# A change to a kernel

A Trainium2 kernel in Tile. Each change is traced through the code before it is run; then its result is given, and at the end why.

## The inputs

From the reference program:

~~~python
D_MODEL = 2048
BATCH = 1
SEQ = 512
DEPTH = 1
D_MIX = D_MODEL
NSA_HEADS = 16
NSA_KV_GROUPS = 4
NSA_REP = NSA_HEADS // NSA_KV_GROUPS
HEAD_DIM = 64
NSA_WIDTH = NSA_HEADS * HEAD_DIM
GMLP_WIDTH = D_MIX - NSA_WIDTH
GMLP_GROUPS = 8
GMLP_GROUP_DIM = GMLP_WIDTH // GMLP_GROUPS
GMLP_CHUNK = 128
CMP_BLOCK = 32
CMP_STRIDE = 16
CMP_HIDDEN = 256
SEL_BLOCK = 64
SEL_TOPK = 16
WINDOW = 512
Q_BLOCK = 128
N_BRANCH = 3
Q_COLS = NSA_WIDTH
KV_COLS = NSA_KV_GROUPS * HEAD_DIM
GATE_COLS = NSA_HEADS * N_BRANCH
IN_COLS = Q_COLS + 6 * KV_COLS + GATE_COLS + 2 * GMLP_WIDTH
D_FF = 5632
CONV_WIDTH = 3
NORM_EPS = 1e-6
LN_EPS = 1e-5
NEG_BIG = -1e30
SEL_BIG = 1e9
kernel_name = "hybrid_nsa_gmlp_convffn"
_drawn_inputs = setup_inputs
def setup_inputs(seed: int = 0) -> dict:
    key = jax.random.key(seed)
    ks = jax.random.split(key, 18)
    f32 = jnp.float32
    nrm = lambda k, shape, s: jax.random.normal(k, shape, f32) * s
    return {
        "x": nrm(ks[0], (BATCH, SEQ, D_MODEL), 1.0),
        "attn_norm_w": 1.0 + nrm(ks[1], (D_MODEL,), 0.02),
        "w_in": nrm(ks[2], (D_MODEL, IN_COLS), D_MODEL ** -0.5),
        "q_norm_w": 1.0 + nrm(ks[3], (HEAD_DIM,), 0.02),
        "k_norm_w": 1.0 + nrm(ks[4], (N_BRANCH, HEAD_DIM), 0.02),
        "cmp_pos": nrm(ks[5], (2, CMP_BLOCK, HEAD_DIM), 0.1),
        "cmp_w1": nrm(ks[6], (2, CMP_BLOCK * HEAD_DIM, CMP_HIDDEN), (CMP_BLOCK * HEAD_DIM) ** -0.5),
        "cmp_w2": nrm(ks[7], (2, CMP_HIDDEN, HEAD_DIM), CMP_HIDDEN ** -0.5),
        "gmlp_ln_w": 1.0 + nrm(ks[8], (GMLP_WIDTH,), 0.02),
        "gmlp_ln_b": nrm(ks[9], (GMLP_WIDTH,), 0.02),
        "spatial_w": nrm(ks[10], (GMLP_GROUPS, GMLP_CHUNK, GMLP_CHUNK), 0.5 * GMLP_CHUNK ** -0.5),
        "spatial_b": 1.0 + nrm(ks[11], (GMLP_GROUPS, GMLP_CHUNK), 0.1),
        "w_out": nrm(ks[12], (D_MIX, D_MODEL), D_MIX ** -0.5),
        "ffn_norm_w": 1.0 + nrm(ks[13], (D_MODEL,), 0.02),
        "w_up": nrm(ks[14], (D_MODEL, 2 * D_FF), D_MODEL ** -0.5),
        "conv_w": nrm(ks[15], (CONV_WIDTH, 2 * D_FF), CONV_WIDTH ** -0.5),
        "conv_b": nrm(ks[16], (2 * D_FF,), 0.02),
        "w_down": nrm(ks[17], (D_FF, D_MODEL), D_FF ** -0.5),
    }
def setup_inputs(seed=0):
    import zlib
    import numpy as np
    out = dict(_drawn_inputs(seed))
    spreads = {}
    factors = {'attn_norm_w': 4.316,
     'q_norm_w': 8.0,
     'k_norm_w': 8.0,
     'gmlp_ln_w': 8.0,
     'gmlp_ln_b': 8.0,
     'ffn_norm_w': 4.065,
     'conv_b': 4.262}
    for name, (base, spread) in spreads.items():
        noise = np.random.default_rng([zlib.crc32(name.encode()), seed]).standard_normal(out[name].shape)
        drawn = base * np.exp(spread * noise) if base else spread * noise
        out[name] = jnp.asarray(drawn.astype(out[name].dtype))
    for name, factor in factors.items():
        out[name] = (out[name] * factor).astype(out[name].dtype)
    return out
~~~

## The kernel

This version passes the check below. Parts that the changes do not touch are left out, as marked.

~~~python
from contextlib import ExitStack
import numpy as np
import concourse.bass as bass
import concourse.tile as tile
from concourse import mybir
from concourse.masks import make_identity
from concourse._compat import with_exitstack
F32 = mybir.dt.float32
F32R = mybir.dt.float32r
I32 = mybir.dt.int32
AF = mybir.ActivationFunctionType
ALU = mybir.AluOpType
PSUM = bass.MemoryType.PSUM
DRAM = bass.MemoryType.DRAM
P = 128
T = 512
D = 2048
KT = D // P
NH, NG, R, DH = 16, 4, 4, 64
NCMP, CS, CB = 31, 16, 32
FF = 5632
FT = FF // P
NEG = -1e34
FLOOR = -1e31
SLOPES = np.power(2.0, -8.0 * np.arange(1, NH + 1) / NH).astype(np.float32)
S1, S2, S3 = 368, 320, 384
FILL = (1, 4, 2, 1)
CHUNKS = (12, 12, 10, 10)
@with_exitstack
def layer(ctx: ExitStack, tc: tile.TileContext, xT, xtok, anw, fnw, w_kc, w_zv, w_zu, w_s1, w_s2, w_s3,
          w_q, cw1, cw2, cpos, qnw, knw, lnw, lnb, spw, spb, woa, wob, wu, wd, cv, dtab, ctab, out):
    nc = tc.nc
    V, A, G, TE = nc.vector, nc.scalar, nc.gpsimd, nc.tensor
    def pool(name, bufs=1, side=None, **kw):
        return tc.tile_pool(name=name, bufs=bufs, side=side, reuse_waits="tile", **kw)
    const = ctx.enter_context(pool("const"))
    ctx_b = ExitStack()
    ctx_g = ExitStack()
    acst = ctx_b.enter_context(pool("acst", side="right"))
    ident = const.tile([P, P], F32, name="ident")
    make_identity(nc, ident)
    ones = const.tile([P, 1], F32, name="ones")
    V.memset(ones, 1.0)
    anw_s = acst.tile([P, KT], F32, name="anw_s")
    nc.sync.dma_start(anw_s, anw)
    warm = const.tile([P, 1], F32, name="warm")
    A.activation(warm, ones, AF.Gelu_apprx_tanh)
    fnw_s = const.tile([P, KT], F32, name="fnw_s")
    G.dma_start(fnw_s, fnw)
    cv_s = const.tile([P, 2 * FT, 4], F32, name="cv_s")
    G.dma_start(cv_s, cv)
    qnw_s = acst.tile([P, NH, DH], F32, name="qnw_s")
# ... lines 53 to 55 left out
    dist = acst.tile([P, T], F32, name="dist")
    G.dma_start(dist, dtab)
    cdist = acst.tile([P, 4, 32], F32, name="cdist")
    G.dma_start(cdist, ctab)
    knw_s = acst.tile([P, 3, DH], F32, name="knw_s")
    for i in range(3):
        G.dma_start(knw_s[:, i], knw[i:i + 1].to_broadcast([P, DH]))
    cpos_s = acst.tile([P, 2, 16], F32, name="cpos_s")
    G.dma_start(cpos_s, cpos)
    gates = acst.tile([P, 4, 48], F32, name="gates")
    rstd = const.tile([P, 4], F32, name="rstd")
    rrow = const.tile([P, T], F32, name="rrow")
    small = ctx.enter_context(pool("small", 2))
    def rsqrt(dst, x):
        n = x.free_size() if hasattr(x, "free_size") else x.shape[-1]
        t = small.tile([P, 32], F32, tag="nt", name="nt")[:, :n]
        ti = small.tile([P, 32], I32, tag="nti", name="nti")[:, :n]
        y = small.tile([P, 32], F32, tag="ny", name="ny")[:, :n]
        V.tensor_scalar(ti, x.bitcast(I32), 1, None, op0=ALU.logical_shift_right)
        V.tensor_scalar(y.bitcast(I32), ti, -1.0, float(0x5F3759DF), op0=ALU.mult, op1=ALU.add)
        for i in range(3):
            V.tensor_tensor(t, x, y, op=ALU.mult)
            V.tensor_tensor(t, t, y, op=ALU.mult)
            V.tensor_scalar(t, t, -0.5, 1.5, op0=ALU.mult, op1=ALU.add)
            V.tensor_tensor(y if i < 2 else dst, y, t, op=ALU.mult)
    def mean_rsqrt(dst, ss, n, eps):
        m = small.tile([P, 32], F32, tag="nm", name="nm")[:, :ss.shape[-1]]
        V.tensor_scalar(m, ss, 1.0 / n, eps, op0=ALU.mult, op1=ALU.add)
        rsqrt(dst, m)
    wraw = ctx.enter_context(pool("wraw", 3))
    wsp = ctx.enter_context(pool("wsp", 3))
    chunks = []
    for j in range(8):
# ... lines 89 to 121 left out
    def load_next(parts=1):
        if len(raws) < len(chunks):
            ap, n = chunks[len(raws)]
            t = wraw.tile([P, 1024], F32, tag="wraw", name="wraw")[:, :n]
            for i in range(parts):
                s = slice(n * i // parts, n * (i + 1) // parts)
                nc.sync.dma_start(t[:, s], ap[:, s])
            raws.append((t, n))
    def split_part(t, n, hi, lo, j, parts, eng):
        s = slice(n * j // parts, n * (j + 1) // parts)
        A.copy(hi[:, s], t[:, s])
        eng.tensor_tensor(lo[:, s], t[:, s], hi[:, s].bitcast(F32), op=ALU.subtract)
    def split_next(parts=0):
        i = len(splits)
        if i < len(chunks):
# ... lines 137 to 139 left out
            hi = wsp.tile([P, 1024], F32R, tag="whi", name="whi")[:, :n]
            lo = wsp.tile([P, 1024], F32R, tag="wlo", name="wlo")[:, :n]
            if not parts:
                parts = 2 if i == 0 else 1
                for j in range(parts):
                    split_part(t, n, hi, lo, j, parts, V)
            splits.append((hi, lo))
            return t, n, hi, lo
    def next_w():
        i = st["i"]
        st["i"] += 1
        while len(splits) < min(i + 2, len(chunks)):
            split_next()
        return splits[i]
    pend = []
    def later(n, fn, *a):
        pend.append([n, fn, a])
    def tick():
        for e in list(pend):
            e[0] -= 1
            if e[0] <= 0:
                pend.remove(e)
                e[1](*e[2])
    def mm3(o, ah, al, bh, bl, start, stop):
        TE.matmul(o, ah, bh, start=start, stop=False)
        TE.matmul(o, ah, bl, start=False, stop=False)
        TE.matmul(o, al, bh, start=False, stop=stop)
    def panel_fm(banks, hs, nk, hook=None):
        for j in range(nk // 2):
            hi, lo = next_w()
            for c in range(4):
                for k in range(2):
                    kt = 2 * j + k
                    w = slice(k * 512 + c * 128, k * 512 + c * 128 + 128)
                    mm3(banks[c], hi[:, w], lo[:, w], hs[kt][0], hs[kt][1], kt == 0, kt == nk - 1)
            if hook:
                hook(j)
            tick()
    def panel_tm(banks, hs, n, hook=None):
        for j in range(8):
            hi, lo = next_w()
            for t in range(4):
                s = slice(t * 128, t * 128 + 128)
                for k in range(2):
                    kt = 2 * j + k
                    w = slice(k * n, k * n + n)
                    o = banks[t][:, :n]
                    TE.matmul(o, hs[kt][0][:, s], hi[:, w], start=kt == 0, stop=False)
                    TE.matmul(o, hs[kt][0][:, s], lo[:, w], start=False, stop=False)
                    TE.matmul(o, hs[kt][1][:, s], hi[:, w], start=False, stop=kt == 15)
            if hook:
                hook(j)
            tick()
    def split(dh, dl, x, eng=None):
        A.copy(dh, x)
        (eng or V).tensor_tensor(dl, x, dh.bitcast(F32), op=ALU.subtract)
    KC = [acst.tile([P, P], F32R, name=f"kc{i}") for i in range(2)]
    VC = acst.tile([32, NG, P], F32R, name="vc")
    dram = ctx.enter_context(pool("dram", space=DRAM))
    QD = [dram.tile([P, R * T], F32R, name=f"qd{g}") for g in range(NG)]
    KD = [dram.tile([P, NG, 4, 2, P], F32R, name=f"kd{i}") for i in range(2)]
    VD = [dram.tile([P, 1024], F32R, name=f"vd{g}") for g in range(NG)]
    AD = [dram.tile([P, 4, 4, P], F32R, name=f"ad{g}") for g in range(NG)]
    with pool("h") as hp, \
            pool("pan", space=PSUM) as pan, \
            pool("mis", 4, space=PSUM) as mis:
        def newpanel():
            return [pan.tile([P, T], F32, tag=f"pb{i}", name=f"pb{i}") for i in range(4)]
        def row_bcast():
            b = pan.tile([P, T], F32, tag="pb0", name="rowb")
            for t in range(4):
                TE.transpose(b[:, t * 128:(t + 1) * 128], rstd[:, t:t + 1].to_broadcast([P, P]), ident)
            A.copy(rrow, b)
        H = []
        for k in range(KT):
            H.append((hp.tile([P, T], F32R, name=f"hh{k}"), hp.tile([P, T], F32R, name=f"hl{k}")))
        gm = ExitStack()
        gm1 = gm.enter_context(pool("gm1"))
        v_s = gm1.tile([P, 4, 1024], F32, name="v_s")
        vsum = gm1.tile([P, 2, 4], F32, name="vsum")
        with pool("cmp") as cp, pool("xin", 3) as xin:
            banks = [mis.tile([P, T], F32, tag="misc", name=f"kv{i}") for i in range(4)]
            ssq = cp.tile([P, 4, 2], F32, name="ssq")
            def load_x(j):
                x2 = xin.tile([P, 2, T], F32, tag="x2", name="x2")
                for k in range(2):
                    nc.sync.dma_start(x2[:, k], xT[j, :, k * T:(k + 1) * T])
                    if j == 0 and k == 0:
                        load_next(2)
                if j == 0:
                    load_next()
                for k in range(2):
                    kt = 2 * j + k
                    A.activation(H[kt][0], x2[:, k], AF.Copy, scale=anw_s[:, kt:kt + 1])
                    V.scalar_tensor_tensor(H[kt][1], x2[:, k], anw_s[:, kt:kt + 1], H[kt][0].bitcast(F32),
                                           op0=ALU.mult, op1=ALU.subtract)
            def sumsq(i):
                t, hf = divmod(i, 2)
                xt = xin.tile([P, 1024], F32, tag="x2", name="xt")
                G.dma_start(xt, xtok[t * 128:(t + 1) * 128, hf * 1024:(hf + 1) * 1024])
                A.activation(xt, xt, AF.Square, accum_out=ssq[:, t, hf:hf + 1])
            load_x(0)
            load_x(1)
            def hook(j):
                if j + 2 < 8:
                    load_x(j + 2)
                if j == 0:
                    sumsq(7)
                if j < 7:
                    sumsq(j)
                if j == 7:
                    s4 = small.tile([P, 4], F32, name="s4")
                    V.tensor_tensor(s4, ssq[:, :, 0], ssq[:, :, 1], op=ALU.add)
                    mean_rsqrt(rstd, s4, D, 1e-6)
                    later(1, row_bcast)
            panel_fm(banks, H, KT, hook)
            BLK = [None, None]
            z = cp.tile([P, 16 * NG], F32, name="z")
            V.memset(z, 0.0)
            def blocks(v, banks):
                bh = cp.tile([P, 16, NG, 32], F32R, tag="bh", name="bh", bufs=2)
                bl = cp.tile([P, 16, NG, 32], F32R, tag="bl", name="bl", bufs=2)
                for b in (bh, bl):
                    V.tensor_copy(b[:, :, :, 31], z.rearrange("p (a b) -> p a b", a=16))
                for f in range(2):
                    raw = cp.tile([P, T], F32, tag="raw", name="raw", bufs=2)
                    V.tensor_tensor(raw, banks[2 * v + f], rrow, op=ALU.mult)
                    for gp in range(2):
                        g = 2 * f + gp
                        rg = cp.tile([P, T], F32, tag="rg", name="rg", bufs=2)
# ... lines 270 to 273 left out
                        bt = cp.tile([P, 2, 8, 31], F32, tag="bt", name="bt")
                        for i in range(2):
                            V.tensor_tensor(bt[:, i], rv[:, :, i:i + NCMP, 0],
                                            cpos_s[:, v, 8 * i:8 * i + 8].rearrange("p (l o) -> p l o", o=1)
                                            .to_broadcast([P, 8, NCMP]), op=ALU.add)
                        bt = bt.rearrange("p i l n -> p (i l) n")
                        A.copy(bh[:, :, g, :31], bt)
                        V.tensor_tensor(bl[:, :, g, :31], bt, bh[:, :, g, :31].bitcast(F32), op=ALU.subtract)
                BLK[v] = bh, bl
            for v in range(2):
                later(1 + v, blocks, v, banks)
            def compress(v):
                bh, bl = BLK[v]
                o = mis.tile([P, T], F32, tag="misc", name="co")[:, :256]
                for j in range(4):
                    hi, lo = next_w()
                    for k in range(4):
                        l2 = 4 * j + k
                        w = slice(k * 256, k * 256 + 256)
                        ah = bh[:, l2].rearrange("p g n -> p (g n)")
                        al = bl[:, l2].rearrange("p g n -> p (g n)")
                        TE.matmul(o, ah, hi[:, w], start=l2 == 0, stop=False)
                        TE.matmul(o, ah, lo[:, w], start=False, stop=False)
                        TE.matmul(o, al, hi[:, w], start=False, stop=l2 == 15)
                ge = cp.tile([P, 256], F32, tag="ge", name="ge", bufs=2)
                A.activation(ge, o, AF.Gelu_apprx_tanh)
                w2 = cp.tile([P, 2, DH], F32, tag="w2", name="w2")
                G.dma_start(w2, cw2[v].rearrange("p (k d) -> p k d", k=2))
                w2h = cp.tile([P, 2, DH], F32R, tag="w2h", name="w2h", bufs=2)
                w2l = cp.tile([P, 2, DH], F32R, tag="w2l", name="w2l", bufs=2)
                split(w2h, w2l, w2)
                later(1, compress2, v, ge, w2h, w2l)
            def compress2(v, ge, w2h, w2l):
                tb = mis.tile([P, T], F32, tag="misc", name="ct")
                for k in range(2):
                    TE.transpose(tb[:, k * 128:(k + 1) * 128], ge[:, k * 128:(k + 1) * 128], ident)
                gh = cp.tile([P, 256], F32R, tag="gh", name="gh")
                gl = cp.tile([P, 256], F32R, tag="gl", name="gl")
                split(gh, gl, tb[:, :256])
                later(1, compress3, v, gh, gl, w2h, w2l)
            def compress3(v, gh, gl, w2h, w2l):
                o2 = mis.tile([P, T], F32, tag="misc", name="co2")[:, :DH]
                for k in range(2):
                    s = slice(k * 128, k * 128 + 128)
                    TE.matmul(o2, gh[:, s], w2h[:, k], start=k == 0, stop=False)
                    TE.matmul(o2, gh[:, s], w2l[:, k], start=False, stop=False)
                    TE.matmul(o2, gl[:, s], w2h[:, k], start=False, stop=k == 1)
                if v == 0:
                    cs = small.tile([P, 1], F32, name="cs")
                    sq = cp.tile([P, DH], F32, tag="sq", name="sq")
                    A.activation(sq, o2, AF.Square, accum_out=cs)
                    cr = small.tile([P, 1], F32, name="cr")
                    mean_rsqrt(cr, cs, DH, 1e-6)
                    kd = cp.tile([P, 2, DH], F32, tag="kd", name="kd")
                    for i in range(2):
                        V.scalar_tensor_tensor(kd[:, i], o2, cr, knw_s[:, 0], op0=ALU.mult, op1=ALU.mult)
                    later(1, compress4, kd)
                else:
                    vt = cp.tile([P, P], F32R, tag="vt", name="vt")
                    split(vt[:, :DH], vt[:, DH:], o2)
                    for g in range(NG):
                        A.copy(VC[:, g], vt[g * 32:(g + 1) * 32].bitcast(F32))
            def compress4(kd):
                tk = mis.tile([P, T], F32, tag="misc", name="ctk")[:, :P]
                TE.transpose(tk, kd.rearrange("p a d -> p (a d)"), ident)
                split(KC[0], KC[1], tk)
            for p in range(2):
                banks = newpanel()
                panel_tm(banks, H, 512, lambda j: compress(p) if j == (5, 1)[p] else None)
                for t in range(4):
                    A.activation(v_s[:, t, p * 512:(p + 1) * 512], banks[t], AF.Gelu_apprx_tanh,
                                 scale=rstd[:, t:t + 1], accum_out=vsum[:, p, t:t + 1])
        bp = ctx_g.enter_context(pool("b", side="right"))
        BB = [[bp.tile([P, T], F32R, name=f"bb{f}_{i}") for i in range(2)] for f in range(8)]
        with pool("ln") as gp:
            lnw_s = gp.tile([P, 1024], F32, name="lnw_s")
            G.dma_start(lnw_s, lnw.to_broadcast([P, 1024]))
            lnb_s = gp.tile([P, 1024], F32, name="lnb_s")
            G.dma_start(lnb_s, lnb.to_broadcast([P, 1024]))
            mu = gp.tile([P, 4], F32, name="mu")
            nmu = gp.tile([P, 4], F32, name="nmu")
            vss = gp.tile([P, 4], F32, name="vss")
            vr = gp.tile([P, 4], F32, name="vr")
            V.tensor_tensor(mu, vsum[:, 0], vsum[:, 1], op=ALU.add)
            V.tensor_scalar(nmu, mu, -1.0 / 1024, None, op0=ALU.mult)
            V.tensor_scalar(mu, mu, 1.0 / 1024, None, op0=ALU.mult)
            for t in range(4):
                jk = gp.tile([P, 1024], F32, tag="jk", name="jk")
                A.activation(jk, v_s[:, t], AF.Square, bias=nmu[:, t:t + 1], accum_out=vss[:, t:t + 1])
            mean_rsqrt(vr, vss, 1024, 1e-5)
            for t in range(4):
                V.tensor_scalar(v_s[:, t], v_s[:, t], mu[:, t:t + 1], vr[:, t:t + 1], op0=ALU.subtract,
                                op1=ALU.mult)
                V.tensor_tensor(v_s[:, t], v_s[:, t], lnw_s, op=ALU.mult)
                V.tensor_tensor(v_s[:, t], v_s[:, t], lnb_s, op=ALU.add)
        with pool("gm2") as gp:
            spb_s = gp.tile([P, 8, P], F32, name="spb_s")
            G.dma_start(spb_s.rearrange("p g t -> p (g t)"), spb.to_broadcast([P, 1024]))
            wth = gp.tile([P, 8, P], F32R, name="wth")
            wtl = gp.tile([P, 8, P], F32R, name="wtl")
            for i in range(2):
                gs = slice(4 * i, 4 * i + 4)
                wt = gp.tile([P, 4, P], F32, tag="wt", name="wt")
# ... lines 377 to 380 left out
            vmix = gp.tile([P, 8, T], F32, name="vmix")
            def mix(g):
                vh = gp.tile([P, 4, P], F32R, tag="vh", name="vh", bufs=2)
                vl = gp.tile([P, 4, P], F32R, tag="vl", name="vl", bufs=2)
                split(vh, vl, v_s[:, :, g * 128:(g + 1) * 128])
                o = mis.tile([P, T], F32, tag="misc", name="mo")
                for n in range(4):
                    mm3(o[:, n * 128:(n + 1) * 128], vh[:, n], vl[:, n], wth[:, g], wtl[:, g], True, True)
                V.tensor_tensor(vmix[:, g].rearrange("p (n t) -> p n t", n=4), o.rearrange("p (n t) -> p n t", n=4),
                                spb_s[:, g:g + 1].to_broadcast([P, 4, P]), op=ALU.add)
            for p in range(2):
                banks = newpanel()
                def hook(j):
                    if p == 0 and j >= 4:
                        mix(2 * (j - 4))
                        mix(2 * (j - 4) + 1)
                panel_fm(banks, H, KT, hook)
                for c in range(4):
                    f = 4 * p + c
                    u = gp.tile([P, T], F32, tag="u", name="u", bufs=2)
# ... lines 401 to 405 left out
        def heads_norm(y, n, w):
            x, sq = y[:, :, 1], y[:, :, 0]
            ss = small.tile([P, 32], F32, tag="hss", name="hss")[:, :n]
            V.tensor_tensor(sq, x, x, op=ALU.mult)
            V.tensor_reduce(ss, sq, axis=mybir.AxisListType.X, op=ALU.add)
            r = small.tile([P, 32], F32, tag="hr", name="hr")[:, :n]
            mean_rsqrt(r, ss, DH, 1e-6)
            V.tensor_tensor(x, x, r.rearrange("p (n o) -> p n o", o=1).to_broadcast([P, n, DH]), op=ALU.mult)
            V.tensor_tensor(x, x, w, op=ALU.mult)
        def evac(tk, banks, n):
            ys = []
            for t in range(4):
                y = tk.tile([P, n, 2, DH], F32, tag="y", name="y", bufs=4)
                A.activation(y[:, :, 1], banks[t][:, :n * DH].rearrange("p (h d) -> p h d", d=DH), AF.Copy,
                             scale=rstd[:, t:t + 1])
                ys.append(y)
            return ys
        with pool("tokq") as tk:
            QT = [tk.tile([P, 4, T], F32R, name=f"qt{g}") for g in range(NG)]
            def queries(q, t, p):
                heads_norm(q, 8, qnw_s[:, p * 8:p * 8 + 8])
                A.copy(q[:, :, 0].bitcast(F32R), q[:, :, 1])
                V.tensor_tensor(q[:, :, 1], q[:, :, 1], q[:, :, 0], op=ALU.subtract)
            def queries_t(q, t, p):
                for gl in range(2):
                    o = mis.tile([P, T], F32, tag="misc", name="qo")
                    for r in range(R):
                        TE.transpose(o[:, r * 128:(r + 1) * 128], q[:, gl * 4 + r].rearrange("p a d -> p (a d)"),
                                     ident)
                    dst = QT[2 * p + gl][:, :, t * 128:(t + 1) * 128]
                    ov = o.rearrange("p (r c) -> p r c", r=R)
                    if gl:
                        A.copy(dst, ov)
                    else:
                        V.tensor_copy(dst, ov)
            def qsave(g):
                nc.sync.dma_start(QD[g].bitcast(F32), QT[g].rearrange("p r t -> p (r t)").bitcast(F32))
            for p in range(2):
                banks = newpanel()
                panel_tm(banks, H, 512)
                for t, y in enumerate(evac(tk, banks, 8)):
                    later(t + 1, queries, y, t, p)
                    later(t + 3, queries_t, y, t, p)
                for i in range(2):
                    later(7 + i, qsave, 2 * p + i)
            banks = newpanel()
            panel_tm(banks, H, S1)
        grp0 = ctx_g.enter_context(pool("grp0", side="right"))
        def group_tiles(pl):
            return (pl.tile([P, R, T], F32R, tag="qt", name="qt"),
                    [pl.tile([P, 4, 2, P], F32R, tag=f"k{i}", name=f"k{i}") for i in range(2)],
                    pl.tile([P, 4, 2, P], F32R, tag="vt", name="vt"))
        def load_q(g, t):
            G.dma_start(t[0].rearrange("p r t -> p (r t)"), QD[g])
        def load_k(g, t):
            for i in range(2):
                G.dma_start(t[1][i], KD[i][:, g])
        def load_v(g, t):
            G.dma_start(t[2].rearrange("p k b c -> p (k b c)"), VD[g])
        first = group_tiles(grp0)
        with pool("tok") as tk:
            VT = tk.tile([P, NG, 4, 2, P], F32R, name="vt")
            def vsplit(t, src, g0, n, br):
                dst = VT[:, g0:g0 + n, t, br]
                s = src.rearrange("p (g d) -> p g d", d=DH)
                A.activation(dst[:, :, :DH], s, AF.Copy, scale=rstd[:, t:t + 1])
                V.scalar_tensor_tensor(dst[:, :, DH:], s, rstd[:, t:t + 1], dst[:, :, :DH].bitcast(F32),
                                       op0=ALU.mult, op1=ALU.subtract)
            def keys(kd, t, br):
                heads_norm(kd, NG, knw_s[:, 1 + br:2 + br].to_broadcast([P, NG, DH]))
                A.copy(kd[:, :, 0], kd[:, :, 1])
            def keys_t(kd, t, br):
                o = mis.tile([P, T], F32, tag="misc", name="ko")
                for g in range(NG):
                    TE.transpose(o[:, g * 128:(g + 1) * 128], kd[:, g].rearrange("p a d -> p (a d)"), ident)
                kh, kl = [tk.tile([P, NG, P], F32R, tag=f"ks{i}", name=f"ks{i}", bufs=2) for i in range(2)]
                split(kh, kl, o.rearrange("p (g c) -> p g c", g=NG))
                G.dma_start(KD[0][:, :, t, br], kh)
                G.dma_start(KD[1][:, :, t, br], kl)
            for t, y in enumerate(evac(tk, banks, NG)):
                later(t + 1, keys, y, t, 0)
                later(t + 3, keys_t, y, t, 0)
            for t in range(4):
                A.activation(gates[:, t], banks[t][:, 256:304], AF.Copy, scale=rstd[:, t:t + 1])
                vsplit(t, banks[t][:, 304:368], 0, 1, 0)
            A.activation(gates, gates, AF.Tanh, scale=0.5)
            V.tensor_scalar(gates, gates, 0.5, 0.5, op0=ALU.mult, op1=ALU.add)
            banks = newpanel()
            panel_tm(banks, H, S2)
            for t, y in enumerate(evac(tk, banks, NG)):
                later(t + 1, keys, y, t, 1)
                later(t + 3, keys_t, y, t, 1)
            later(7, load_q, 0, first)
            later(7, load_k, 0, first)
            for t in range(4):
                vsplit(t, banks[t][:, 256:320], 1, 1, 0)
            banks = newpanel()
            panel_tm(banks, H, S3)
            for t in range(4):
                vsplit(t, banks[t][:, 0:128], 2, 2, 0)
                vsplit(t, banks[t][:, 128:384], 0, 4, 1)
            for g in range(NG):
                G.dma_start(VD[g], VT[:, g].rearrange("p k b c -> p (k b c)"))
                if g == 0:
                    load_v(0, first)
    res_p = ctx.enter_context(pool("res"))
    X1 = [res_p.tile([P, T], F32, name=f"x1_{f}") for f in range(KT)]
    with pool("att") as ap, pool("ps_s", 3, space=PSUM) as pss, pool("ps_t", 3, space=PSUM) as pst, \
            pool("ps_o", 1, space=PSUM) as pso, pool("ps_f", 1, space=PSUM) as psf:
        def load_group(g):
            t = group_tiles(ap if g % 2 else grp0)
            load_q(g, t)
            load_k(g, t)
            load_v(g, t)
            return t
        class Unit:
            def __init__(self, g, qb, grp):
                self.g, self.qb, self.grp = g, qb, grp
                self.nk = (qb + 1) * 128
                self.qs = slice(qb * 128, qb * 128 + 128)
            def start(self):
                qt = self.grp[0]
                self.mx = ap.tile([P, R, 4], F32, tag="mx", name="mx", bufs=2)
                self.sm = ap.tile([P, 3, R], F32, tag="sm", name="sm", bufs=2)
                self.mc = ap.tile([P, R], F32, tag="mc", name="mc", bufs=2)
                self.ps = ps = pss.tile([P, T], F32, tag="s", name="pc")[:, :128]
                for r in range(R):
                    for i in range(2):
                        TE.matmul(ps[:, r * 32:(r + 1) * 32], qt[:, r, self.qs], KC[i][:, g * 32:(g + 1) * 32],
                                  start=i == 0, stop=i == 1)
            def soft_c(self):
                g, qb, ps = self.g, self.qb, self.ps
                self.pc = pc = ap.tile([P, R, 32], F32, tag="pcs", name="pcs", bufs=2)
                for r in range(R):
                    V.tensor_tensor_reduce(out=pc[:, r], in0=ps[:, r * 32:(r + 1) * 32], in1=cdist[:, qb],
                                           scale=-float(SLOPES[g * 4 + r]), scalar=-FLOOR, op0=ALU.add, op1=ALU.min,
                                           accum_out=self.mc[:, r:r + 1])
                V.tensor_tensor(pc, self.mc.rearrange("p (r o) -> p r o", o=1).to_broadcast([P, R, 32]), pc,
                                op=ALU.subtract)
                A.activation(pc, pc, AF.Exp)
                V.tensor_reduce(self.sm[:, 0], pc, axis=mybir.AxisListType.X, op=ALU.add)
                self.pb = [ap.tile([P, R, T], F32, tag="pb", name="pb", bufs=4)[:, :, :self.nk] for _ in range(2)]
            def scores(self, r):
                qt, kt, vt = self.grp
                qb = self.qb
                self.s = []
                for b in range((qb + 2) // 2):
                    k0, k1 = 2 * b, min(2 * b + 2, qb + 1)
                    n = k1 - k0
                    s = pss.tile([P, T], F32, tag="s", name="s")[:, :n * 256]
                    for i in range(2):
                        TE.matmul(s, qt[:, r, self.qs], kt[i][:, k0:k1].rearrange("p k b c -> p (k b c)"),
                                  start=i == 0, stop=i == 1)
                    self.s.append(s.rearrange("p (k r c) -> p k r c", r=2, c=128))
            def soft(self, r):
                qb, pb = self.qb, self.pb
                nb = len(self.s)
                mx = self.mx[:, r]
                for b, sv in enumerate(self.s):
                    k0, k1 = 2 * b, min(2 * b + 2, qb + 1)
                    n = k1 - k0
                    c0 = T - self.nk + k0 * 128
                    for br in range(2):
                        V.tensor_tensor_reduce(
                            out=pb[br][:, r, k0 * 128:k1 * 128].rearrange("p (k c) -> p k c", c=128),
                            in0=sv[:, :, br], in1=dist[:, c0:c0 + n * 128].rearrange("p (k c) -> p k c", c=128),
                            scale=-float(SLOPES[self.g * 4 + r]), scalar=mx[:, 2 + br:3 + br] if b else 3e38,
                            op0=ALU.add, op1=ALU.min,
                            accum_out=mx[:, br:br + 1] if b == nb - 1 else mx[:, 2 + br:3 + br])
            def exp(self, r):
                pb, mx = self.pb, self.mx[:, r]
                for br in range(2):
                    A.activation(pb[br][:, r], pb[br][:, r], AF.Exp, bias=mx[:, br:br + 1], scale=-1.0,
                                 accum_out=self.sm[:, 1 + br, r:r + 1])
            def norm(self):
                g, qb, sm, pc = self.g, self.qb, self.sm, self.pc
# ... lines 582 to 587 left out
                for k in range(qb + 1):
                    for br in range(2):
                        t = self.pb[br][:, :, k * 128:(k + 1) * 128]
                        G.tensor_tensor(t, t, sm[:, 1 + br].rearrange("p (r o) -> p r o", o=1).to_broadcast([P, R, P]),
                                        op=ALU.mult)
                self.todo = [(32, [pc[:, r] for r in range(R)], VC[:, g])]
                for k in range(qb + 1):
                    for br in range(2):
                        self.todo.append((P, [self.pb[br][:, r, k * 128:(k + 1) * 128] for r in range(R)],
                                          self.grp[2][:, k, br]))
            def part(self, i):
                c = {3: (0, 1, 2, 3, 3), 5: (0, 1, 3, 4, 5), 7: (0, 1, 3, 5, 7), 9: (0, 1, 4, 7, 9)}[len(self.todo)]
                return range(c[i], c[i + 1])
            def flip(self, i):
                rows, srcs, vw = self.todo[i]
                pt = pst.tile([P, T], F32, tag="pt", name="pt")
                for r in range(R):
                    TE.transpose(pt[:rows, r * 128:(r + 1) * 128], srcs[r], ident)
                ph = ap.tile([P, T], F32R, tag="ph", name="ph", bufs=3)
                pl = ap.tile([P, T], F32R, tag="pl", name="pl", bufs=3)
                split(ph[:rows], pl[:rows], pt[:rows])
                self.todo[i] = rows, ph, pl, vw
            def values(self, i):
                rows, ph, pl, vw = self.todo[i]
                if i == 0:
                    self.o = pso.tile([P, T], F32, tag="o", name="o")
                TE.matmul(self.o, vw, ph[:rows], start=i == 0, stop=False)
                TE.matmul(self.o, vw, pl[:rows], start=False, stop=i == len(self.todo) - 1)
            def fold1(self):
                self.fo = ap.tile([P, T], F32, tag="fo", name="fo")
                A.copy(self.fo[64:128], self.o[64:128])
            def fold2(self):
                self.af = af = ap.tile([P, 2, P], F32, tag="af", name="af")
                ov = self.o.rearrange("p (f r c) -> p f r c", f=2, r=2)
                fv = self.fo.rearrange("p (f r c) -> p f r c", f=2, r=2)
                for r in range(2):
                    V.tensor_tensor(af[r * 64:(r + 1) * 64], ov[0:64, :, r], fv[64:128, :, r], op=ALU.add)
            def fold3(self):
                at = ap.tile([P, 4, P], F32R, tag="at", name="at", bufs=1)
                split(at[:, 0:2], at[:, 2:4], self.af)
                nc.sync.dma_start(AD[self.g][:, :, self.qb].bitcast(F32), at.bitcast(F32))
        def filler():
            for f in range(KT):
                nc.sync.dma_start(X1[f], xT[f // 2, :, (f % 2) * T:(f % 2 + 1) * T])
                bank = psf.tile([P, T], F32, tag="f", name="f")
                hi, lo = splits[st["i"]]
                st["i"] += 1
                nxt = split_next(2)
                for k in range(8):
                    if k in (1, 4):
                        split_part(*nxt, k // 4, 2, V if f == KT - 1 else G)
                    w = slice(k * 128, k * 128 + 128)
                    mm3(bank, hi[:, w], lo[:, w], BB[k][0], BB[k][1], k == 0, k == 7)
                    yield (X1[f], bank) if k == 7 else None
        fill = filler()
        def add(x):
            if x:
                V.tensor_tensor(x[0], x[1], x[0], op=ALU.add)
        def slot(u, r, n):
            cur = unit(u)
            old, part = (unit(u - 2), 3) if r == 0 else (unit(u - 1), r - 1)
            items = list(old.part(part)) if old else []
            for i in items[:2] if r != 1 else ():
                old.flip(i)
            done = unit(u - 2)
            if r == 1 and done:
                done.fold1()
            if cur:
                if r == 0:
                    cur.start()
                cur.scores(r)
            last = (cur, r - 1) if r else (unit(u - 1), 3)
            if last[0]:
                last[0].exp(last[1])
            x = None
            for _ in range(n):
                add(x)
                x = next(fill, None)
            if cur:
                if r == 0:
                    cur.soft_c()
                cur.soft(r)
            add(x)
            if r == 0 and unit(u - 1):
                unit(u - 1).norm()
# ... lines 673 to 676 left out
            if r == 1 and old:
                old.flip(0)
                return
            for i in items[2:]:
                old.flip(i)
# ... lines 682 to 685 left out
        def unit(u):
            return U[u] if 0 <= u < len(U) else None
        units = [(g, qb) for g in range(NG) for qb in range(4)]
        grps = [first] + [None] * 3
        U = []
        while len(splits) < st["i"] + 1:
            split_next()
        with tc.manual_schedule(engines={mybir.EngineType.SP, mybir.EngineType.PE, mybir.EngineType.DVE, mybir.EngineType.Activation}):
            for _ in range(8):
                add(next(fill))
            for u in range(len(units) + 2):
                if u < len(units):
                    g, qb = units[u]
                    U.append(Unit(g, qb, grps[g]))
                for r in range(R if u <= len(units) else 3):
                    slot(u, r, FILL[r] if u < 12 else FILL[r] // 2 + (r == 0))
                    if u < len(units) and qb == 1 and r == 2 and g + 1 < NG:
                        grps[g + 1] = load_group(g + 1)
            for x in fill:
                add(x)
    ctx_g.close()
    sacc = ctx.enter_context(pool("sacc")).tile([P, T], F32, name="sacc")
    with pool("ps1", 2, space=PSUM) as pan:
        def newpanel():
            return [pan.tile([P, T], F32, tag=f"pb{i}", name=f"pb{i}") for i in range(4)]
        xw = ctx.enter_context(pool("xw"))
        XW = [[xw.tile([P, T], F32R, name=f"x{i}{k}") for i in "hl"] for k in range(KT)]
        def ffn_in(k):
            xh, xl = XW[k]
            A.activation(xh, X1[k], AF.Copy, scale=fnw_s[:, k:k + 1])
            V.scalar_tensor_tensor(xl, X1[k], fnw_s[:, k:k + 1], xh.bitcast(F32), op0=ALU.mult, op1=ALU.subtract)
        with ctx_b, pool("a", side="right") as apool, pool("sq", 2) as sp:
            CAT = []
            for g in range(NG):
                t = apool.tile([P, 4, T], F32R, name=f"a{g}")
# ... lines 721 to 723 left out
            for p in range(4):
                banks = newpanel()
                panel_fm(banks, CAT, 8)
                for c in range(4):
# ... lines 728 to 731 left out
                    else:
                        sq = sp.tile([P, T], F32, tag="sq", name="sq")
# ... lines 734 to 736 left out
        with pool("g", 12) as gpool, pool("cv") as cvp:
            def rstd2(j):
                if j == 4:
                    b = pan.tile([P, T], F32, tag="pb0", name="sb")
                    for t in range(4):
                        TE.matmul(b[:, t:t + 1], sacc[:, t * 128:(t + 1) * 128], ones, start=True, stop=True)
                    mean_rsqrt(rstd, b[:, :4], D, 1e-6)
                if j == 6:
                    b = pan.tile([P, T], F32, tag="pb0", name="sb2")
                    for t in range(4):
                        TE.transpose(b[:, t * 128:(t + 1) * 128], rstd[:, t:t + 1].to_broadcast([P, P]), ident)
                    A.copy(rrow, b)
            HN = [cvp.tile([P, 2 + T], F32, name=f"hn{i}") for i in range(4)]
# ... lines 750 to 752 left out
            for ci, c in enumerate(CHUNKS):
                GT = []
                for p in range(f0 // 2, (f0 + c) // 2):
                    banks = newpanel()
                    panel_fm(banks, XW, KT, rstd2 if p == 0 else None)
                    for i in range(2):
                        f = 2 * p + i
                        y = []
                        for half in range(2):
# ... lines 762 to 764 left out
                            a = cvp.tile([P, T], F32, tag="ya", name="ya", bufs=3)
# ... lines 766 to 771 left out
                        gh = gpool.tile([P, T], F32R, tag="gh", name="gh")
                        gl = gpool.tile([P, T], F32R, tag="gl", name="gl")
# ... lines 774 to 784 left out
def _distance_tables():
    d = np.arange(128)[:, None] + 384 - np.arange(T)[None, :]
    t = np.arange(T).reshape(4, 128, 1).transpose(1, 0, 2)
    n = np.arange(32)
    c = t - (n * CS + 15.5)
    ok = (n * CS + CB - 1 <= t) & (n < NCMP)
    return np.where(d >= 0, -d, NEG).astype(np.float32), np.where(ok, -c, NEG).astype(np.float32)
def _layout(i):
    def panels(w, n):
        k, m = w.shape
        return w.reshape(k // 256, 2, P, m // n, n).transpose(3, 0, 2, 1, 4).reshape(m // n, k // 256, P, 2 * n)
# ... lines 796 to 828 left out
_INS = ["xT", "xtok", "anw", "fnw", "w_kc", "w_zv", "w_zu", "w_s1", "w_s2", "w_s3", "w_q", "cw1", "cw2", "cpos",
        "qnw", "knw", "lnw", "lnb", "spw", "spb", "woa", "wob", "wu", "wd", "cv", "dtab", "ctab"]
def build(nc, shapes):
    args = [nc.dram_tensor(f"in_{n}_dram", shapes[n], F32, kind="ExternalInput").ap() for n in _INS]
    args.append(nc.dram_tensor("out_0_dram", (KT, P, T), F32, kind="ExternalOutput").ap())
    with tile.TileContext(nc) as tc:
        layer(tc, *args)
def kernel(**inputs):
    import concourse.bacc as _bacc
    from concourse.bass_utils import run_bass_kernel_spmd as _run
    nc = _bacc.Bacc("TRN2", target_bir_lowering=False, num_devices=1)
    z = {k: np.ascontiguousarray(v) for k, v in _layout(inputs).items()}
    build(nc, {k: v.shape for k, v in z.items()})
    r = _run(nc, [{f"in_{n}_dram": z[n] for n in _INS}], core_ids=[0])
    o = r.results[0]["out_0_dram"]
    return np.ascontiguousarray(o.reshape(D, T).T).reshape(1, T, D)
~~~

## The check

Each version is built for the chip and then run in the instruction-level simulator with its race detector on. The run must end, and the outputs must be finite and agree with the reference within bounds. A version can fail by a data race, a semaphore race, a deadlock, NaN or inf, wrong values, a read of memory that it has not written, or a refusal by the build. The simulator fills memory that was never written with NaN and refuses most reads of bytes that still belong to an earlier tile. Tile gives a tile its slot at its first write; tiles of one tag take their slots in the order in which the code first writes them, while other ready work may be reordered; a deadlock over slots is found when the kernel is built.

## Change 1, to the kernel above

~~~diff
--- before.py
+++ after.py
@@ -42,7 +42,7 @@
     ones = const.tile([P, 1], F32, name="ones")
     V.memset(ones, 1.0)
     anw_s = acst.tile([P, KT], F32, name="anw_s")
-    nc.sync.dma_start(anw_s, anw)
+    G.dma_start(anw_s, anw)
     warm = const.tile([P, 1], F32, name="warm")
     A.activation(warm, ones, AF.Gelu_apprx_tanh)
     fnw_s = const.tile([P, KT], F32, name="fnw_s")
@@ -196,7 +196,7 @@
     KC = [acst.tile([P, P], F32R, name=f"kc{i}") for i in range(2)]
     VC = acst.tile([32, NG, P], F32R, name="vc")
     dram = ctx.enter_context(pool("dram", space=DRAM))
-    QD = [dram.tile([P, R * T], F32R, name=f"qd{g}") for g in range(NG)]
+    QD = [dram.tile([P, R, T], F32R, name=f"qd{g}") for g in range(NG)]
     KD = [dram.tile([P, NG, 4, 2, P], F32R, name=f"kd{i}") for i in range(2)]
     VD = [dram.tile([P, 1024], F32R, name=f"vd{g}") for g in range(NG)]
     AD = [dram.tile([P, 4, 4, P], F32R, name=f"ad{g}") for g in range(NG)]
@@ -235,7 +235,7 @@
                                            op0=ALU.mult, op1=ALU.subtract)
             def sumsq(i):
                 t, hf = divmod(i, 2)
-                xt = xin.tile([P, 1024], F32, tag="x2", name="xt")
+                xt = xin.tile([P, 1024], F32, tag="xt", name="xt", bufs=2)
                 G.dma_start(xt, xtok[t * 128:(t + 1) * 128, hf * 1024:(hf + 1) * 1024])
                 A.activation(xt, xt, AF.Square, accum_out=ssq[:, t, hf:hf + 1])
             load_x(0)
@@ -243,15 +243,7 @@
             def hook(j):
                 if j + 2 < 8:
                     load_x(j + 2)
-                if j == 0:
-                    sumsq(7)
-                if j < 7:
-                    sumsq(j)
-                if j == 7:
-                    s4 = small.tile([P, 4], F32, name="s4")
-                    V.tensor_tensor(s4, ssq[:, :, 0], ssq[:, :, 1], op=ALU.add)
-                    mean_rsqrt(rstd, s4, D, 1e-6)
-                    later(1, row_bcast)
+                sumsq(j)
             panel_fm(banks, H, KT, hook)
             BLK = [None, None]
             z = cp.tile([P, 16 * NG], F32, name="z")
@@ -280,6 +272,12 @@
                         A.copy(bh[:, :, g, :31], bt)
                         V.tensor_tensor(bl[:, :, g, :31], bt, bh[:, :, g, :31].bitcast(F32), op=ALU.subtract)
                 BLK[v] = bh, bl
+            def stat():
+                s4 = small.tile([P, 4], F32, name="s4")
+                V.tensor_tensor(s4, ssq[:, :, 0], ssq[:, :, 1], op=ALU.add)
+                mean_rsqrt(rstd, s4, D, 1e-6)
+            stat()
+            later(1, row_bcast)
             for v in range(2):
                 later(1 + v, blocks, v, banks)
             def compress(v):
@@ -420,8 +418,21 @@
                              scale=rstd[:, t:t + 1])
                 ys.append(y)
             return ys
+        grp0 = ctx_g.enter_context(pool("grp0", side="right"))
+        def group_tiles(pl):
+            return (pl.tile([P, R, T], F32R, tag="qt", name="qt"),
+                    [pl.tile([P, 4, 2, P], F32R, tag=f"k{i}", name=f"k{i}") for i in range(2)],
+                    pl.tile([P, 4, 2, P], F32R, tag="vt", name="vt"))
+        def load_q(g, t):
+            G.dma_start(t[0], QD[g])
+        def load_k(g, t):
+            for i in range(2):
+                G.dma_start(t[1][i], KD[i][:, g])
+        def load_v(g, t):
+            G.dma_start(t[2].rearrange("p k b c -> p (k b c)"), VD[g])
+        first = group_tiles(grp0)
         with pool("tokq") as tk:
-            QT = [tk.tile([P, 4, T], F32R, name=f"qt{g}") for g in range(NG)]
+            QT = [first[0]] + [tk.tile([P, 4, T], F32R, name=f"qt{g}") for g in range(1, NG)]
             def queries(q, t, p):
                 heads_norm(q, 8, qnw_s[:, p * 8:p * 8 + 8])
                 A.copy(q[:, :, 0].bitcast(F32R), q[:, :, 1])
@@ -438,36 +449,26 @@
                         A.copy(dst, ov)
                     else:
                         V.tensor_copy(dst, ov)
-            def qsave(g):
-                nc.sync.dma_start(QD[g].bitcast(F32), QT[g].rearrange("p r t -> p (r t)").bitcast(F32))
+                    if 2 * p + gl:
+                        nc.sync.dma_start(QD[2 * p + gl][:, :, t * 128:(t + 1) * 128].bitcast(F32), dst.bitcast(F32))
             for p in range(2):
                 banks = newpanel()
                 panel_tm(banks, H, 512)
                 for t, y in enumerate(evac(tk, banks, 8)):
                     later(t + 1, queries, y, t, p)
                     later(t + 3, queries_t, y, t, p)
-                for i in range(2):
-                    later(7 + i, qsave, 2 * p + i)
             banks = newpanel()
             panel_tm(banks, H, S1)
-        grp0 = ctx_g.enter_context(pool("grp0", side="right"))
-        def group_tiles(pl):
-            return (pl.tile([P, R, T], F32R, tag="qt", name="qt"),
-                    [pl.tile([P, 4, 2, P], F32R, tag=f"k{i}", name=f"k{i}") for i in range(2)],
-                    pl.tile([P, 4, 2, P], F32R, tag="vt", name="vt"))
-        def load_q(g, t):
-            G.dma_start(t[0].rearrange("p r t -> p (r t)"), QD[g])
-        def load_k(g, t):
-            for i in range(2):
-                G.dma_start(t[1][i], KD[i][:, g])
-        def load_v(g, t):
-            G.dma_start(t[2].rearrange("p k b c -> p (k b c)"), VD[g])
-        first = group_tiles(grp0)
         with pool("tok") as tk:
-            VT = tk.tile([P, NG, 4, 2, P], F32R, name="vt")
+            VT = tk.tile([P, NG - 1, 4, 2, P], F32R, name="vt")
             def vsplit(t, src, g0, n, br):
-                dst = VT[:, g0:g0 + n, t, br]
                 s = src.rearrange("p (g d) -> p g d", d=DH)
+                if g0 == 0:
+                    vsplit1(t, first[2][:, t, br:br + 1], s[:, :1])
+                    g0, n, s = 1, n - 1, s[:, 1:]
+                if n:
+                    vsplit1(t, VT[:, g0 - 1:g0 - 1 + n, t, br], s)
+            def vsplit1(t, dst, s):
                 A.activation(dst[:, :, :DH], s, AF.Copy, scale=rstd[:, t:t + 1])
                 V.scalar_tensor_tensor(dst[:, :, DH:], s, rstd[:, t:t + 1], dst[:, :, :DH].bitcast(F32),
                                        op0=ALU.mult, op1=ALU.subtract)
@@ -480,8 +481,9 @@
                     TE.transpose(o[:, g * 128:(g + 1) * 128], kd[:, g].rearrange("p a d -> p (a d)"), ident)
                 kh, kl = [tk.tile([P, NG, P], F32R, tag=f"ks{i}", name=f"ks{i}", bufs=2) for i in range(2)]
                 split(kh, kl, o.rearrange("p (g c) -> p g c", g=NG))
-                G.dma_start(KD[0][:, :, t, br], kh)
-                G.dma_start(KD[1][:, :, t, br], kl)
+                for i, k in enumerate((kh, kl)):
+                    G.dma_start(KD[i][:, 1:, t, br], k[:, 1:])
+                    G.tensor_copy(first[1][i][:, t, br], k[:, 0].bitcast(F32))
             for t, y in enumerate(evac(tk, banks, NG)):
                 later(t + 1, keys, y, t, 0)
                 later(t + 3, keys_t, y, t, 0)
@@ -495,8 +497,6 @@
             for t, y in enumerate(evac(tk, banks, NG)):
                 later(t + 1, keys, y, t, 1)
                 later(t + 3, keys_t, y, t, 1)
-            later(7, load_q, 0, first)
-            later(7, load_k, 0, first)
             for t in range(4):
                 vsplit(t, banks[t][:, 256:320], 1, 1, 0)
             banks = newpanel()
@@ -504,10 +504,8 @@
             for t in range(4):
                 vsplit(t, banks[t][:, 0:128], 2, 2, 0)
                 vsplit(t, banks[t][:, 128:384], 0, 4, 1)
-            for g in range(NG):
-                G.dma_start(VD[g], VT[:, g].rearrange("p k b c -> p (k b c)"))
-                if g == 0:
-                    load_v(0, first)
+            for g in range(1, NG):
+                G.dma_start(VD[g], VT[:, g - 1].rearrange("p k b c -> p (k b c)"))
     res_p = ctx.enter_context(pool("res"))
     X1 = [res_p.tile([P, T], F32, name=f"x1_{f}") for f in range(KT)]
     with pool("att") as ap, pool("ps_s", 3, space=PSUM) as pss, pool("ps_t", 3, space=PSUM) as pst, \
~~~

### Trace

**Step 1. The diff, in order.**
- `anw_s` load moves from the SP queue to the Pool queue.
- `QD[g]` becomes `[P, R, T]`, with the same bytes.
- `sumsq` gets its own tag `xt`, `bufs=2`, in pool `xin`.
- The hook loses its `j == 7` branch and calls `sumsq(j)` every trip.
- `stat()` runs after `panel_fm`, followed by `later(1, row_bcast)`, which touches PSUM tag `pb0`.
- `grp0` and `first` are made before `tokq`, and `QT[0]` is `first[0]`.
- `qsave` is replaced by per-`t` stores into `QD`.
- `VT` has 3 groups; group 0 goes to `first[2]` through `vsplit1`.
- `keys_t` stores groups 1..3 and copies group 0 on Pool into `first[1]`.
- The loads into `first` and the group 0 `VD` store are gone.

**Step 2. `anw_s`.** Source and destination are both fp32, and Pool may issue it. Tile puts the completion wait before the first reader. The move costs only latency.

**Step 3. `sumsq` coverage.** The old order was 7, 0, 1, …, 6. The new order is j = 0 → (t 0, half 0), j = 3 → (1, 1), j = 7 → (3, 1). All eight columns of `ssq` are written before `stat` reads `ssq[:, :, 0]` and `ssq[:, :, 1]`. `xin` grows by 2 × 4096 = 8192 bytes. `x2` keeps three slots, used by `load_x` alone. Nothing in the sums changes.

**Step 4. When does `row_bcast` run now?** In the old code `hook(7)` called `later(1, row_bcast)`, and the `tick()` right after that hook, still inside `panel_fm`, took the count to 0. The rowb transposes therefore preceded any `newpanel()` write. The panel itself used `mis` banks, so `pb0` was free.

In the new code `later(1, row_bcast)` follows `panel_fm`, so its last tick has passed. No call between there and the loop `for p in range(2)` ticks: the rest are definitions. The next tick is the one at the end of trip j = 0 of `panel_tm(banks, H, 512, ...)` with p = 0. The queue then holds row_bcast(1), blocks 0 (1) and blocks 1 (2). `row_bcast` goes first, so `rrow` is written before `blocks` reads it in program order. That ordering suspicion closes.

**Step 5. Which tile holds `pb0` at that tick?** `pan` is `pool("pan", space=PSUM)` with one buffer, and `newpanel` makes `pb0` to `pb3`. Trip j = 0 has already issued `TE.matmul(o, hs[kt][0][:, s], hi[:, w], start=kt == 0, stop=False)` on `banks[0]`, its first write. That tile owns the only `pb0` slot. Its last accesses are the j = 7 matmuls and then `A.activation(v_s[:, t, p * 512:...], banks[t], AF.Gelu_apprx_tanh, ...)`.

`b = pan.tile([P, T], F32, tag="pb0", name="rowb")` is first written after it. Same-tag first writes keep code order, so rowb waits for `banks[0]` to be drained. Could that be only a delay, with the scheduler running trips 1..7 first? PE work that is ready may go ahead, so the trips in between must be followed.

**Step 6. Can trips 1 to 7 finish without rowb?** Trips 1..5 need `H` and weights only. `hook(5)` calls `compress(0)`, since `(5, 1)[p]` is 5 for p = 0. Its stationary operands are `bh, bl = BLK[0]`, and they depend on `V.tensor_tensor(raw, banks[2 * v + f], rrow, op=ALU.mult)`, with `rrow` from `A.copy(rrow, b)`, hence on rowb. The omitted lines inside `blocks` sit between that `raw` write and the `bt` chain. The printed use of `rrow` and the use of `rv` suggest the dependence, but lines 270 to 273 are not visible. Their role is taken only as making `rv` from `raw`; `raw` has no other printed purpose.

Now the weights. `compress(0)` takes four chunks, call them c..c+3, each by `next_w()`. Panel trip j = 6 takes c+4. `wsp` has 3 slots per tag, so `whi` for c+3 needs the slot of c, and c+4 needs that of c+1. Both are freed only after the compress matmuls of `hi[:, w]`. Those matmuls wait for `bh`. First writes on tag `whi` are in code order, so c+4 cannot overtake c+3. Trip 6 therefore cannot get its weights before `compress(0)` has run.

The cycle closes:
- rowb waits for the release of `banks[0]`.
- That release waits for trips 6 and 7.
- Trip 6 waits for a `whi`/`wlo` slot.
- That slot waits for the `compress(0)` matmuls.
- `compress(0)` waits for `blocks` and `rrow`, which wait for rowb.

Reordering ready work cannot break it, as every edge is data or a single-tag slot.

**Step 7. A second edge of the same cycle.** The four `kv` banks fill all four `misc` slots until `blocks` reads them, and `compress(0)` writes `co` on tag `misc`. The reads multiply by `rrow` in printed code. So even if the hidden `rv` lines were otherwise, `co` waits for a `kv` bank whose release waits for `rrow`. This closes the doubt of step 6 with printed lines alone.

**Step 8. SBUF space at `tokq`.** The bytes are:
- const 4128, acst 11456, small at least 1728, wraw 12288, wsp 24576;
- h 65536, b 32768, grp0 20480;
- tokq 3 × 8192 + 4 × 4096 = 40960.

The sum is 213920. The Trainium skill's SBUF page gives 224 KiB less 16 KiB scratch, about 208 KiB (212992). The sum is 928 above that. The page writes the figure as approximate, so a refusal is possible but the margin does not make it certain. The `cmp` phase comes to about 207776 and fits.

**Step 9. Group 0 tiles.** `queries_t` writes `QT[0]` for t = 0..3, so `first[0]` is complete. `keys_t` fills `first[1][i][:, t, br]` for all eight (t, br). `G.tensor_copy` has SBUF on both sides, legal for Pool. In `vsplit` the S1 call has g0 = 0, n = 1: it fills `first[2]` and leaves n = 0. The S2 call lands on `VT[:, 0:1]`, the first S3 call on `VT[:, 1:3]`, and the last on group 0 plus `VT[:, 0:3]`. `VD[g]` for 1..3 reads `VT[:, g - 1]`. The indices agree.

**Step 10. `QD`.** The stores cover four `t` slices for g = 1..3. `load_q` reads whole `QD[g]` only for g ≥ 1, with matching shape `[P, R, T]`. Tile tracks the DRAM tile.

**Step 11. Weighing.** The slot cycle of steps 5 to 7 exists on every schedule and lies early in the kernel. The space excess is narrow and rests on an approximate limit. The forecast is a deadlock over `pb0`, reported when the kernel is built, with a space refusal as the alternative.

Verdict before the run: it deadlocks (chance of passing: 4 in 100).

### Result

The version was refused by the build.

~~~text
ValueError: Not enough space for pool "tokq" with 40 kb per partition, max_allocated=0 in MemoryType.SB. There was 38.9375 kb per partition left
  Pool allocated at kernel.py:434
  line 839, in kernel: build(nc, {k: v.shape for k, v in z.items()})
  line 833, in build: layer(tc, *args)
~~~

## Trying a fix

Step 8 found the overrun; by the message "tokq" needs 40 kb (40960 bytes), 38.9375 kb (39872) remain, 1088 short. `grp0` spends 12288 there on idle key and value tiles, so only `qt` should precede `tokq`. Steps 4 to 7 found the still hidden `pb0` cycle, mended by calling `row_bcast` at once.

~~~diff
--- before.py
+++ after.py
@@ -278,5 +278,5 @@
                 mean_rsqrt(rstd, s4, D, 1e-6)
             stat()
-            later(1, row_bcast)
+            row_bcast()
             for v in range(2):
                 later(1 + v, blocks, v, banks)
@@ -419,7 +419,7 @@
                 ys.append(y)
             return ys
-        grp0 = ctx_g.enter_context(pool("grp0", side="right"))
-        def group_tiles(pl):
-            return (pl.tile([P, R, T], F32R, tag="qt", name="qt"),
+        grpq = ctx_g.enter_context(pool("grpq", side="right"))
+        def group_tiles(pl, qt):
+            return (qt,
                     [pl.tile([P, 4, 2, P], F32R, tag=f"k{i}", name=f"k{i}") for i in range(2)],
                     pl.tile([P, 4, 2, P], F32R, tag="vt", name="vt"))
@@ -431,7 +431,7 @@
         def load_v(g, t):
             G.dma_start(t[2].rearrange("p k b c -> p (k b c)"), VD[g])
-        first = group_tiles(grp0)
+        q0 = grpq.tile([P, R, T], F32R, tag="qt", name="qt")
         with pool("tokq") as tk:
-            QT = [first[0]] + [tk.tile([P, 4, T], F32R, name=f"qt{g}") for g in range(1, NG)]
+            QT = [q0] + [tk.tile([P, 4, T], F32R, name=f"qt{g}") for g in range(1, NG)]
             def queries(q, t, p):
                 heads_norm(q, 8, qnw_s[:, p * 8:p * 8 + 8])
@@ -460,4 +460,6 @@
             banks = newpanel()
             panel_tm(banks, H, S1)
+        grp0 = ctx_g.enter_context(pool("grp0", side="right"))
+        first = group_tiles(grp0, q0)
         with pool("tok") as tk:
             VT = tk.tile([P, NG - 1, 4, 2, P], F32R, name="vt")
@@ -512,5 +514,6 @@
             pool("ps_o", 1, space=PSUM) as pso, pool("ps_f", 1, space=PSUM) as psf:
         def load_group(g):
-            t = group_tiles(ap if g % 2 else grp0)
+            qt = (ap if g % 2 else grpq).tile([P, R, T], F32R, tag="qt", name="qt")
+            t = group_tiles(ap if g % 2 else grp0, qt)
             load_q(g, t)
             load_k(g, t)
~~~

The 12288 bytes that leave the `tokq` phase exceed the 1088 missing, and the `tok` phase totals about 201632, which fits. The rowb tile is now written before `banks[0]`, so the panel waits for it rather than the reverse. Group 2 still reuses the same `qt` slot. The remaining risk is a fault in the new direct writes into `first`, such as the Pool copies of keys, though their indices agree. A pass is likely. Chance of passing: 82 in 100.

The patched version passed the check.

The run confirms that the patch cures the refusal over `tokq` and that the whole version passes, without a run on a chip. It does not prove the `pb0` hunk alone, since the cycle was never run. With that hunk `banks[0]` waits for the copy into `rrow`, as it does in the kernel before change 1. Restoring the `j == 7` branch of the hook would also place rowb ahead of the panel. Group 0 still skips its round trip through DRAM.

## Why change 1 failed

A pool has to fit in what the pools still open leave free. The rule shows in the message; the sizes come from the code. Before change 1 `grp0` opened only after `tokq` had closed. There `tokq` needs 49152 bytes, and without `grp0` about 60352 would be free. Moving `QT[0]` out saved 8192 bytes inside `tokq`, but `grp0` took 20480 outside it.

On a chip. The build refuses this version, so no program exists and nothing reaches a chip.

The trace in hindsight. Step 8 reached the cause, but formed an excess of 928 bytes, 160 less than the message gives. Its printed items recount correctly, so those bytes lie in the approximate limit or in something not itemised; which one is not settled.

Step 11 went wrong. It forecast the slot deadlock and called the space refusal only an alternative. Place in the kernel was taken for order of detection. The message comes out of the call `layer(tc, *args)`, while scheduling takes place on leaving `with tile.TileContext(nc) as tc`. A pool that does not fit is therefore met before any slot deadlock, and an overrun on a sum of listed tiles deserved more weight.

The cycle over `pb0` in steps 5 to 7 stands on the printed lines, but no run showed it. The patched version does not have it: `row_bcast()` is called directly after `stat()`, before `newpanel()` supplies the banks of the next panel.

To carry over. When a change opens a pool earlier, keeps one open longer or makes one larger, add up all the pools that are open together. Rank an overrun ahead of a suspected slot deadlock, because here the pool is refused while `layer` is being traced and scheduling comes only when the `TileContext` is left.
